# A change to a kernel

A Trainium2 kernel in raw Bass. Each change is traced through the code before it is run; then its result is given, and at the end why.

## The inputs

From the reference program:

~~~python
D_MODEL = 1024
BATCH = 1
SEQ = 1024
DEPTH = 1
DEC_BATCH = 8
DEC_SEQ = 1
PAST_LEN = 1024
PAGE_SIZE = 128
CHUNK = 128
A_GROUPS = 8
A_GROUP_DIM = 64
A_WIDTH = A_GROUPS * A_GROUP_DIM
HEAD_DIM = 64
HEADS_PER_GROUP = 4
DILATION_GROUPS = ((128, 1), (512, 4), (2048, 16))
N_DGROUPS = len(DILATION_GROUPS)
B_QK_WIDTH = N_DGROUPS * HEADS_PER_GROUP * HEAD_DIM
B_OUT_WIDTH = HEADS_PER_GROUP * HEAD_DIM
ROPE_THETA = 10000.0
IN_SPLITS = (A_WIDTH, 2 * A_WIDTH, 2 * A_WIDTH + B_QK_WIDTH, 2 * A_WIDTH + 2 * B_QK_WIDTH,
             2 * A_WIDTH + 3 * B_QK_WIDTH, 2 * A_WIDTH + 3 * B_QK_WIDTH + D_MODEL)
IN_WIDTH = 2 * A_WIDTH + 3 * B_QK_WIDTH + 2 * D_MODEL
N_EXPERT_GROUPS = 4
EXPERTS_PER_GROUP = 8
N_EXPERTS = N_EXPERT_GROUPS * EXPERTS_PER_GROUP
TOP_K = 2
D_EXPERT = 512
MOE_BLOCK = 128
EPS = 1e-6
kernel_name = 'gated_gmlp_dilated_swa_hiermoe_step'
~~~

The reference program's inputs, by name, type and shape:

~~~text
x_prompt: float32 [1, 1024, 1024]
x_sample: float32 [8, 1, 1024]
cache_kv_g0: float32 [1, 8, 128, 2, 4, 64]
cache_kv_g1: float32 [1, 8, 512, 2, 4, 64]
cache_kv_g2: float32 [1, 8, 1024, 2, 4, 64]
norm1_g: float32 [1, 1024]
w_in: float32 [1, 1024, 5376]
b_in: float32 [1, 5376]
a_ln_g: float32 [1, 512]
a_ln_b: float32 [1, 512]
w_spatial: float32 [1, 8, 128, 128]
b_spatial: float32 [1, 8, 128]
w_a_proj: float32 [1, 512, 1024]
w_b_proj: float32 [1, 256, 1024]
w_o: float32 [1, 1024, 1024]
norm2_g: float32 [1, 1024]
w_group_router: float32 [1, 1024, 4]
b_group_router: float32 [1, 4]
w_expert_router: float32 [1, 1024, 32]
b_expert_router: float32 [1, 32]
w_gate: float32 [1, 32, 1024, 512]
w_up: float32 [1, 32, 1024, 512]
w_down: float32 [1, 32, 512, 1024]
final_norm_g: float32 [1024]
~~~

## The kernel

This version passes the check below. Parts that the changes do not touch are left out, as marked.

~~~python
from contextlib import ExitStack, contextmanager
import numpy as np
import concourse.bass as bass
from concourse import mybir
from concourse.alu_op_type import AluOpType as ALU
ACT = mybir.ActivationFunctionType
F32 = mybir.dt.float32
F32R = mybir.dt.float32r
I32 = mybir.dt.int32
X = mybir.AxisListType.X
P = 128
D = 1024
KD = D // P
SEQ = 1024
NS = 8
TOK = SEQ + NS
NT = SEQ // P
TILES = NT + 1
PAST = 1024
AW = 512
NG = 3
# ... lines 22 to 25 left out
H = 4
DH = 64
HW = H * DH
# ... lines 29 to 31 left out
NE = 32
# ... lines 33 to 39 left out
CW = 256
# ... lines 41 to 44 left out
ZW = COL_GB + D
CHUNKS = []
for _g in range(NG):
    CHUNKS += [("v", _g, COL_V + _g * HW), ("q", _g, COL_Q + _g * HW), ("k", _g, COL_K + _g * HW)]
    if _g < 2:
        CHUNKS.append(("va", _g, COL_VA + _g * CW))
CHUNKS += [("u", i, COL_U + i * CW) for i in range(2)]
NC1 = len(CHUNKS)
for _i in range(4):
    CHUNKS += [("ga", _i, COL_GA + _i * CW), ("gb", _i, COL_GB + _i * CW)]
NCH = len(CHUNKS)
TC = 344
NTC = TOK // TC
STEPS = []
# ... lines 59 to 67 stand in the diff
ATT = [(g, j) for g in range(NG) for j in range(NT)]
ATT_AT = [FIRST_STEP[4 * g + 3] + 1 + j for g, j in ATT]
AT_STEP = {s: a for a, s in enumerate(ATT_AT)}
def rows(t):
    return P if t < NT else NS
def has_prev(g, j):
# ... lines 74 to 88 stand in the diff
    if g == 1:
        return ap.rearrange("(f p r) c -> p r f c", p=P, r=4)
    return ap.rearrange("(p r) c -> p r c", r=NT)
# ... lines 92 to 96 left out
    return ap.rearrange("(i r) c -> r i c", r=NT)[t]
def keeps(g, t):
    return t < NT and t * P >= SEQ - KEEP[g]
# ... lines 100 to 105 stand in the diff
        front = []
        def sem(name):
            front.append(nc.alloc_semaphore(name))
            return front[-1]
        def sem_b(name):
            return ctx.enter_context(nc.semaphore(name))
        def scratch(name, shape, dt=F32):
            return nc.dram_tensor(name, shape, dt, kind="Internal").ap()
        att_d = scratch("att_records", (NG, TOK, AR))
        v_d = scratch("v_rows", (NG, SEQ, HW))
        new_d = scratch("sample_qkv", (NG * 3, NS, HW))
# ... lines 117 to 123 left out
        class Region:
            def __init__(self, at, end=top):
                self.at, self.end = at, end
            def __call__(self, name, shape, dt=F32):
                size = int(np.prod(shape[1:])) * 4
                t = nc.alloc_sbuf_tensor_at(name, shape, dt, offset=self.at)
                self.at += (size + 31) // 32 * 32
                assert self.at <= self.end, (name, self.at, self.end)
                return t
        keep = Region(base)
        ident = keep("ident", [P, P])
# ... lines 135 to 138 left out
        bcol = keep("bias_columns", [P, ZW // P])
# ... lines 140 to 145 left out
        hh = r0("h_T_hi", [P, KD, TOK], F32R)
        hl = r0("h_T_lo", [P, KD, TOK], F32R)
# ... lines 148 to 153 left out
        def bank(i):
            return psum[:, i, :]
        def chain_of(eng, s):
            n = [0]
            def link(ins):
                n[0] += 1
                ins.then_inc(s, 1)
                eng.wait_ge(s, n[0])
            return link
# ... lines 163 to 167 left out
        kv_p = [out[2 + g].rearrange("l b s two h e -> (l b s) two (h e)") for g in range(NG)]
        kv_s = [out[5 + g].rearrange("l b s two h e -> (l b s) two (h e)") for g in range(NG)]
        v_chunk = out[8].rearrange("l b s c -> (l b s) c")
        r1 = Region(r1_at)
        va = r1("va", [P, TILES, AW])
# ... lines 173 to 193 stand in the diff
        rx = Region(r1_at, u_at)
        junk = rx("square_junk", [P, D])
        brows = rx("bias_rows", [ZW // P, P])
# ... lines 197 to 200 left out
        s_bcol = sem("bias_columns_ready")
# ... lines 202 to 209 left out
        s_b = [sem(f"bias_chunk_in{i}") for i in range(2)]
        s_cs = sem("cos_sin_in")
        s_wh = sem("w_hi_ready")
        s_wl = sem("w_lo_ready")
# ... lines 214 to 223 stand in the diff
        s_ln = sem("va_moments_ready")
        s_sc = sem("scores_ready")
        s_sb = sem("scores_masked")
# ... lines 227 to 230 left out
        s_pTb = sem("prob_T_half1")
        s_pv = sem("values_weighted")
        s_rec = sem("record_ready")
# ... lines 234 to 263 stand in the diff
            return n // 4 + 1
        with nc.Block() as block:
            @block.sync
            def _(sp):
# ... lines 268 to 270 left out
                    sp.dma_start(xin[0:rows(t), t % 3, :], x_rows[t]).then_inc(s_x[t % 3], 16)
                def load_chunk(c):
                    kind, _, col = CHUNKS[c]
# ... lines 274 to 282 stand in the diff
                sp.dma_start(g1row[:], a["norm1_g"][0].partition_broadcast(P)).then_inc(s_const, 16)
                sp.dma_start(ident[:], a["c_ident"]).then_inc(s_const, 16)
                sp.dma_start(brows[:], a["b_in"][0].rearrange("(j p) -> j p", p=P)).then_inc(s_const, 16)
                load_x(1)
# ... lines 287 to 321 stand in the diff
                    if g:
                        sp.wait_ge(s_pv, NT * g)
                    dst = vg[:].rearrange("p (r f) c -> p r f c", f=2) if g == 1 else vg[:]
                    sp.dma_start(dst, gather_rows(v_d[g], g)).then_inc(s_vg, 16)
                def store_record(n):
                    g, j = ATT[n]
                    sp.wait_ge(s_rec, n + 1)
                    sp.dma_start(perm_rows(att_d[g, 0:SEQ], g, j), rec[:, n % 4, :]) \
                      .then_inc(s_recd[n % 4], 16)
                for i in range(NSTEP + 3):
                    if i + 3 < TILES:
                        load_x(i + 3)
                    c = STEPS[i][0] if i < NSTEP else None
                    if i < NSTEP and i == FIRST_STEP[c]:
                        if 1 <= c and c + 1 <= NC1:
                            load_chunk(c + 1)
# ... lines 338 to 380 stand in the diff
                    r = rows(t)
                    act.wait_ge(s_hT, t + 1)
                    for half in range(2):
                        src = bank(3 + 2 * (t % 2) + half).rearrange("p (k q) -> p k q", k=4)[:, :, 0:r]
                        nc.scalar.copy(hh[:, 4 * half:4 * half + 4, t * P:t * P + r], src).then_inc(s_hh, 1)
                def norm_root(t):
# ... lines 387 to 393 left out
                    nc.scalar.activation(ss[0:r, t:t + 1], ss[0:r, t:t + 1], ACT.Sqrt, scale=1.0 / D,
                                         bias=eps[0:r, :]).then_inc(s_sq, 1)
# ... lines 396 to 400 left out
                nc.scalar.copy(bcol[:], bank(0)[:, 0:ZW // P]).then_inc(s_bcol, 1)
                def split_hi(c):
                    act.wait_ge(s_w[c % 2], 16 * (c // 2 + 1))
                    if c >= 2:
                        act.wait_ge(s_pj, FIRST_STEP[c - 1])
# ... lines 406 to 413 left out
                for i in range(NSTEP + 3):
# ... lines 415 to 418 left out
                    if i < NSTEP and i == SPLIT_AT[STEPS[i][0]]:
                        split_hi(STEPS[i][0] + 1)
                    if i < NSTEP and CHUNKS[STEPS[i][0]][0] == "u":
# ... lines 422 to 440 stand in the diff
                        nc.scalar.copy(probT[:, 0:H, :].rearrange("p a q -> p (a q)"), bank(5)).then_inc(s_pTa, 1)
                    if i in AT_STEP:
# ... lines 443 to 446 left out
                        for h in range(H):
                            e = nc.scalar.activation(prob[:, h, k0:2 * P], prob[:, h, k0:2 * P], ACT.Exp,
                                                     bias=rec[:, b % 4, HW + h:HW + h + 1],
                                                     accum_out=rec[:, b % 4, HW + H + h:HW + H + h + 1])
                        e.then_inc(s_ex, 1)
                    if i >= 1 and i - 1 < NSTEP and CHUNKS[STEPS[i - 1][0]][0] == "va":
                        c, t, _ = STEPS[i - 1]
                        half = va[0:rows(t), t, CHUNKS[c][1] * CW:(CHUNKS[c][1] + 1) * CW]
                        act.wait_ge(s_z, DPOS[i - 1] + 1)
                        nc.scalar.activation(half, half, ACT.Gelu_apprx_tanh).then_inc(s_gelu, 1)
            @block.vector
            def _(dve):
# ... lines 459 to 477 left out
                def norm_rows(t):
# ... lines 479 to 484 left out
                    nc.vector.scalar_tensor_tensor(xr, xr, rs, g1row[0:r, :], ALU.mult, ALU.mult).then_inc(s_hn, 1)
# ... lines 486 to 492 left out
                for i in range(NSTEP + 3):
                    if i + 3 < TILES:
                        norm_rows(i + 3)
                    if i < NSTEP and i == SPLIT_AT[STEPS[i][0]]:
                        split_lo(STEPS[i][0] + 1)
                    if i in DPOS:
                        c, t, _ = STEPS[i]
# ... lines 500 to 528 stand in the diff
                        nc.vector.tensor_copy(rec[:, b % 4, 0:HW], bank(7)[:, 0:HW]).then_inc(s_rec, 1)
                    if i >= 1 and i - 1 in AT_STEP:
                        b = AT_STEP[i - 1]
# ... lines 532 to 535 left out
                    if i in AT_STEP:
# ... lines 537 to 547 left out
                        for pair in range(2):
                            src = bank(3 + pair).rearrange("p (h k) -> p h k", h=2)[:, :, k0:2 * P]
                            nc.vector.scalar_tensor_tensor(
                                prob[:, pair:H:2, k0:2 * P], src, SCALE,
                                m.to_broadcast([P, 2, 2 * P - k0]), ALU.mult, ALU.add).then_inc(s_sb, 1)
# ... lines 553 to 564 left out
            def _(pe):
                pe.wait_ge(s_const, 16 * 3)
                nc.tensor.transpose(bank(0)[:, 0:ZW // P], brows[:], ident[0:ZW // P, 0:ZW // P]).then_inc(s_bT, 1)
                def norm_T(t):
# ... lines 569 to 572 left out
                    for k in range(KD):
                        dst = bank(3 + 2 * (t % 2) + k // 4)[:, (k % 4) * P:(k % 4) * P + r]
# ... lines 575 to 583 left out
                def project(i):
                    c, t, j = STEPS[i]
                    kind, g, _ = CHUNKS[c]
                    if i < TILES:
                        pe.wait_ge(s_hl, 2 * (i + 1))
                    if i == 0:
                        pe.wait_ge(s_bcol, 1)
                    if i == FIRST_STEP[c]:
# ... lines 592 to 594 left out
                    for k in range(KD):
                        H_, L_ = wh[:, c % 2, k], wl[:, c % 2, k]
                        if kind == "u":
                            dst = bank(i % 2)[:, 0:TC]
# ... lines 599 to 604 stand in the diff
                            trio = ((xs[0], H_), (xs[0], L_), (xs[1], H_))
                        for n, (st, mv) in enumerate(trio):
                            m = nc.tensor.matmul(dst, st, mv, start=(k == 0 and n == 0),
                                                 stop=(k == KD - 1 and n == 2))
                    m.then_inc(s_pj, 1)
                for i in range(NSTEP + 3):
                    if i < NSTEP:
# ... lines 612 to 625 stand in the diff
                        g, j = ATT[b]
                        pe.wait_ge(s_pTa, b + 1)
                        if j == 0:
# ... lines 629 to 641 left out
                    if i >= 1 and i - 1 in AT_STEP:
# ... lines 643 to 649 left out
                        for h in range(H):
                            m = nc.tensor.transpose(bank(5)[:, h * P:(h + 1) * P], prob[:, h, P:2 * P], ident[:])
                            if has_prev(g, j):
                                m = nc.tensor.transpose(bank(6)[:, h * P:(h + 1) * P], prob[:, h, 0:P], ident[:])
                        m.then_inc(s_pT, 1)
                    if i in AT_STEP:
# ... lines 656 to 662 stand in the diff
                            hp = slice(DH * (h % 2), DH * (h % 2) + DH)
                            keys = kT[hp, h // 2, j * P - P + k0:(j + 1) * P]
                            m = nc.tensor.matmul(bank(3 + h % 2)[:, (h // 2) * 2 * P + k0:(h // 2 + 1) * 2 * P],
                                                 qT[hp, h // 2, j * P:(j + 1) * P], keys, start=True, stop=True)
                        m.then_inc(s_sc, 1)
        kc = Region(r1b_at)("cached_kv", [P, NS, 2 * HW])
        e_at = r1b_at + 4 * TOK * 4
        sal = nc.alloc_sbuf_tensor_at("s_a_T_lo", [P, 4, TOK], F32R, offset=u_at)
# ... lines 671 to 810 left out
        def gate_logits(act, steps):
            for s in steps:
# ... lines 813 to 816 left out
                nc.scalar.copy(glo[:, f % 2, j * TC:(j + 1) * TC], gate_bank(s)).then_inc(s_gl, 1)
# ... lines 818 to 826 left out
        def unit_hi(act, u):
# ... lines 828 to 830 left out
            nc.scalar.copy(abh[:, u % 2, 0:proj_k(u)], abr[:, 0:proj_k(u)]).then_inc(s_abh, 1)
# ... lines 832 to 839 left out
        with nc.Block() as block:
            @block.sync
            def _(sp):
                sp.dma_start(wsp[:], a["w_spatial"][0].rearrange("g t s -> t g s")).then_inc(s_mc, 16)
                sp.dma_start(causal[:], a["c_causal_T"]).then_inc(s_mc, 16)
                sp.dma_start(lng[:], a["a_ln_g"][0].partition_broadcast(P)).then_inc(s_mc, 16)
                sp.dma_start(lnb[:], a["a_ln_b"][0].partition_broadcast(P)).then_inc(s_mc, 16)
                bs = a["b_spatial"][0].rearrange("(m two) t -> two m t", two=2)
                for two in range(2):
                    sp.dma_start(bsb[64 * two:64 * two + 64], bs[two].partition_broadcast(64)).then_inc(s_mc, 16)
                with nc.allow_non_contiguous_dma(reason="eight single elements each"):
                    sp.dma_start(w00[:], a["w_spatial"][0, :, 0, 0:1].rearrange("g o -> o g")[0]
                                 .partition_broadcast(NS)).then_inc(s_mc, 16)
                    sp.dma_start(b00[:], a["b_spatial"][0, :, 0:1].rearrange("g o -> o g")[0]
                                 .partition_broadcast(NS)).then_inc(s_mc, 16)
                caches = [a[f"cache_kv_g{g}"][0].rearrange("b (s d) two h e -> s b d (two h e)", d=d)[:, :, 0, :]
                          for g, d in enumerate(DIL)]
                def load_group(g):
# ... lines 858 to 860 left out
                    sp.dma_start(qb[:].rearrange("p b c -> p (b c)"),
                                 new_d[3 * g].rearrange("b c -> (b c)").partition_broadcast(P)).then_inc(s_qb, 16)
# ... lines 863 to 866 left out
                def load_wo(c):
                    if c >= 2:
                        sp.wait_ge(s_wol, c - 1)
                    sp.dma_start(raw[:, c % 2], wo_v[:, :, c * CW:(c + 1) * CW]).then_inc(s_wo[c % 2], 16)
# ... lines 871 to 874 left out
                sp.dma_start(v_chunk, va[0:NS, NT, :]).then_inc(s_vno, 16)
                load_gate_chunk(sp, 4)
                sp.wait_ge(s_vno, 16)
                for g in range(NG):
# ... lines 879 to 881 left out
                    for h in range(H):
                        sp.dma_start(att_d[g, SEQ:TOK, h * DH:(h + 1) * DH],
                                     us[h:h + 1, :, h * DH:(h + 1) * DH]).then_inc(s_uso, 16)
# ... lines 885 to 889 left out
                sp.wait_ge(s_uso, 16 * 6 * NG)
# ... lines 891 to 907 left out
            @block.gpsimd
            def _(pool):
                pool.wait_ge(s_mc, 16 * 8)
                for t in range(TILES):
# ... lines 912 to 918 stand in the diff
                        pool.wait_ge(s_oc, t - 1)
                    pool.dma_start(cmb[:, t % 2], att_d[:, t * P:(t + 1) * P, :].rearrange("g t c -> t g c")) \
                        .then_inc(s_cm[t % 2], 16)
                pool.wait_ge(s_sa, TILES)
                for t in range(NT):
                    load_records(t)
                    if t == 4:
                        pool.wait_ge(s_ss, NG)
                        pool.dma_start(new[:], new_d.rearrange("n b c -> b n c")).then_inc(s_new, 16)
                pool.wait_ge(s_uso, 16 * 6 * NG)
                for n in range(2):
                    pool.dma_start(st6[:, n, 0:NG, :], stat_d[:, n].rearrange("g (b h) -> b g h", h=H)) \
                        .then_inc(s_scu, 16)
                pool.wait_ge(s_oc, NT - 1)
                pool.dma_start(cmb[0:NS, 0, :, 0:HW], att_d[:, SEQ:TOK, 0:HW].rearrange("g b c -> b g c")) \
                    .then_inc(s_scu, 16)
            @block.scalar
            def _(act):
                nc.scalar.activation(mv[:, 0:NT, 1], mv[:, 0:NT, 1], ACT.Sqrt, bias=eps[:]).then_inc(s_sd, 1)
                nc.scalar.activation(mv[0:NS, NT, 1:2], mv[0:NS, NT, 1:2], ACT.Sqrt,
                                     bias=eps[0:NS, :]).then_inc(s_sd, 1)
# ... lines 940 to 982 left out
                for half in range(2):
                    nc.scalar.copy(sah[:, 2 * half:2 * half + 2, :], uT[:, 2 * half:2 * half + 2, :]).then_inc(s_sah, 1)
                    gate_logits(act, LAST[1 + half:2 + half])
                gate_logits(act, LAST[3:])
                def wo_hi(c):
                    act.wait_ge(s_wo[c % 2], 16 * (c // 2 + 1))
                    nc.scalar.copy(woh[:, c], raw[:, c % 2]).then_inc(s_woh, 1)
                for s, (u, n, j) in enumerate(GS):
# ... lines 991 to 997 left out
                    nc.scalar.activation(x_, x_, ACT.Sigmoid, bias=bcol[:, f:f + 1]).then_inc(s_sg, 1)
            @block.vector
            def _(dve):
# ... lines 1001 to 1005 left out
                for t in range(TILES):
                    r = rows(t)
                    nc.vector.tensor_scalar(va[0:r, t, :], va[0:r, t, :], mv[0:r, t, 0:1], mv[0:r, t, 1:2],
                                            ALU.subtract, ALU.mult).then_inc(s_nv, 1)
                split_lo_chunk(dve, 1)
                dve.wait_ge(s_mc, 16 * 8)
                for half in range(2):
                    dve.wait_ge(s_wsT, half + 1)
                    nc.vector.tensor_tensor(wsT[:, 4 * half:4 * half + 4, :],
                                            bank(6 + half).rearrange("p (g t) -> p g t", g=4),
                                            causal[:].unsqueeze(1).to_broadcast([P, 4, P]),
                                            ALU.mult).then_inc(s_wsm, 1)
# ... lines 1018 to 1063 left out
                def combine(t):
# ... lines 1065 to 1104 left out
                    else:
                        link(red)
                        vs = new[:].rearrange("p (g w) c -> p g w c", g=NG)
                        for g in range(NG):
# ... lines 1109 to 1111 left out
                            add = nc.vector.tensor_tensor(ocm[0:NS, :], ocm[0:NS, :], vs[:, g, 2, :], ALU.add)
# ... lines 1113 to 1145 left out
                for s, (u, n, j) in enumerate(GS):
# ... lines 1147 to 1150 left out
                    dst = mrg[:, 2 * (u // 2) + n, j * TC:(j + 1) * TC]
# ... lines 1152 to 1164 left out
            def _(pe):
# ... lines 1166 to 1173 left out
                for t in range(NT):
# ... lines 1175 to 1177 left out
                    for g in range(8):
                        dst = bank(t % 2)[64 * (g % 2):64 * (g % 2) + 64, (g // 2) * P:(g // 2 + 1) * P]
# ... lines 1180 to 1436 left out
        with nc.Block() as block:
            @block.sync
            def _(sp):
# ... lines 1440 to 1504 left out
            def _(pool):
                for buf in (1, 0):
                    pool.wait_ge(s_wop, TILES - buf)
                    pool.memset(xg[:, buf], 0.0).then_inc(s_xz, 1)
                pool.wait_ge(s_xz, 2)
                for i in range(2):
                    pool.wait_ge(s_h2o[i], 16 * len(range(i, TILES, 2)))
                pool.wait_ge(s_tb, 1)
                count = pool.alloc_register("awaited_count")
                def gather(b, buf):
                    if later(b, 2):
                        pool.wait_ge(s_xT, b - 1)
                    if later(b, 1):
                        pool.wait_ge(s_xg, 16 * b)
                    if later(b, 2):
                        nc.gpsimd.tensor_copy(idx[:], tab[:, bass.ds(b, 1)]).then_inc(s_ix, 1)
                        pool.reg_mov(count, b - 1)
                        pool.wait_ge(s_ix, 1)
                        pool.wait_ge(s_ix, count)
                    pool.indirect_dma_start(xg[:, buf], None, h2_d[:, :],
                                            bass.IndirectOffsetOnAxis(ap=idx[:] if later(b, 2) else tab[:, b:b + 1],
                                                                      axis=0),
                                            bounds_check=TOK - 1, oob_is_err=False).then_inc(s_xg, 16)
                def scatter(b):
                    if later(b, 1):
                        pool.wait_ge(s_yo, 16 * b)
                    nc.gpsimd.tensor_copy(odx[:], tab[:, bass.ds(b + NBMAX, 1)]).then_inc(s_ox, 1)
                    pool.reg_mov(count, b + 1)
                    pool.wait_ge(s_ox, 1)
                    pool.wait_ge(s_ox, count)
                    pool.reg_mov(count, 2 * b + 2)
                    pool.wait_ge(s_ox, 1)
                    pool.wait_ge(s_y, count)
                    pool.indirect_dma_start(ys_d[:, :], bass.IndirectOffsetOnAxis(ap=odx[:], axis=0),
                                            yb[:], None, bounds_check=2 * TOK - 1,
                                            oob_is_err=False).then_inc(s_yo, 16)
                def body(b, even, odd):
                    gather(b + 1, 1 - odd)
                    if later(b, 2):
                        scatter(b - 2)
                gather(0, 0)
                last2 = over_blocks(pool, body)
                scatter(last2)
                scatter(last2 + 1)
                pool.wait_ge(s_xg, 16 * last2 + 48)
                pool.wait_ge(s_yo, 16 * last2 + 32)
            @block.scalar
            def _(act):
# ... lines 1553 to 1557 left out
                def root(t):
# ... lines 1559 to 1563 left out
                    nc.scalar.activation(ss[0:r, t:t + 1], ss[0:r, t:t + 1], ACT.Sqrt, scale=1.0 / D,
                                         bias=eps[0:r, :]).then_inc(s_sq5, 1)
# ... lines 1566 to 1645 left out
                for i, t in enumerate(ORDER):
# ... lines 1647 to 1656 left out
                    nc.scalar.activation(ss[0:r, t:t + 1], ss[0:r, t:t + 1], ACT.Sqrt, scale=1.0 / D,
                                         bias=eps[0:r, :]).then_inc(s_sq8, 1)
            @block.vector
            def _(dve):
# ... lines 1661 to 1883 left out
            def _(pe):
# ... lines 1885 to 1915 left out
                def ranks(t):
                    dst = rank_bank(t)[:, 0:NE]
# ... lines 1918 to 1998 left out
                def down(b, halves=range(2), last=False):
# ... lines 2000 to 2005 left out
                    for u in halves:
# ... lines 2007 to 2010 left out
                        at = u if last else 4 + u
# ... lines 2012 to 2037 left out
                for n, t in enumerate(BY_PE):
# ... lines 2039 to 2042 left out
                    for half in range(2):
                        cols = slice(512 * half, 512 * half + 512)
                        dst = bank(2 * (n % 2) + half)
# ... lines 2046 to 2095 left out
~~~

## The check

Each version is built for the chip and then run in the instruction-level simulator with its race detector on. The run must end, and the outputs must be finite and agree with the reference within bounds. A version can fail by a data race, a semaphore race, a deadlock, NaN or inf, wrong values, a read of memory that it has not written, or a refusal by the build. The simulator fills memory that was never written with NaN and refuses most reads of bytes that still belong to an earlier tile.

## Change 1, to the kernel above

~~~diff
--- before.py
+++ after.py
@@ -59,9 +59,12 @@
 for _c in range(NC1):
     if CHUNKS[_c][0] == "u":
         STEPS += [(_c, n, j) for n in range(2) for j in range(NTC)]
+    elif CHUNKS[_c][0] in "qk":
+        STEPS += [(_c, n, j) for j in range(3) for n in range(2)]
     else:
         STEPS += [(_c, t, 0) for t in range(TILES)]
 NSTEP = len(STEPS)
+TJ = ((0, 352), (352, 704), (704, TOK))
 FIRST_STEP = [min(i for i, s in enumerate(STEPS) if s[0] == c) for c in range(NC1)]
 FIRST_STEP.append(NSTEP)
 SPLIT_AT = [FIRST_STEP[c] + (6 if c == 0 else 1) for c in range(NC1)]
@@ -74,15 +77,6 @@
     return (g == 0 and j > 0) or (g == 1 and j % 2 == 1)
 def token_cols(t):
     return slice(t * P, t * P + rows(t))
-def place_cols(ap, g, t):
-    if g == 0:
-        return ap[:, :, t * P:(t + 1) * P]
-    n = 4 if g == 1 else NT
-    return ap.rearrange("p a (r i) -> p a r i", r=n)[:, :, :, t * P // n:(t + 1) * P // n]
-def by_residue(ap, g):
-    if g == 0:
-        return ap
-    return ap.rearrange("p a (i r) -> p a r i", r=4 if g == 1 else NT)
 def gather_rows(ap, g):
     if g == 0:
         return ap.rearrange("(j p) c -> p j c", p=P)
@@ -100,6 +94,17 @@
 def kept_rows(ap, g, t):
     first = t * P - (SEQ - KEEP[g])
     return ap[first:first + P]
+KEPT_COLS = [[7], [2 * n + 1 for n in range(4)], list(range(NT))]
+TURNS = []
+for _g in range(NG):
+    TURNS += [(FIRST_STEP[4 * _g + 3] + 1 + _n, _g, _t) for _n, _t in enumerate([None] + KEPT_COLS[_g])]
+TURN_AT = {at: n for n, (at, _, _) in enumerate(TURNS)}
+KEPT_POS = {n: m for m, n in enumerate(n for n, (_, _, t) in enumerate(TURNS) if t is not None)}
+COS_AT = 6
+def turned_rows(ap, g, n):
+    if g == 0:
+        return ap
+    return ap.rearrange("(i r) c -> r i c", r=4 if g == 1 else NT)[KEPT_COLS[g].index(n)]
 def build(nc, a, out):
     ctx = ExitStack()
     with ctx:
@@ -173,21 +178,24 @@
         u_at = r1.at
         uT = r1("u_T", [P, 4, TOK])
         r1b_at = r1.at
-        qT = r1("q_T", [P, 2, SEQ])
-        kT = r1("k_T", [P, 2, SEQ])
+        qT = r1("q_T", [P, 2, TOK])
+        kT = r1("k_T", [P, 2, TOK])
         vg = r1("v_group", [P, NT, HW])
         vn = r1("v_natural", [P, 4, HW])
-        cs = r1("cos_sin", [P, TILES, 2 * DH])
         brow = r1("bias_row", [P, 2, CW])
+        cs = Region(r1.at, r1.at + 12288)("cos_sin", [P, TILES, 2, 2 * DH])
+        cosT, sinT = uT[:, 2], uT[:, 3]
         prob = r1("prob", [P, H, 2 * P])
         probT = r1("prob_T", [P, 2 * H, P])
         rec = r1("record", [P, 4, AR])
         mask = r1("mask_band", [P, 2 * P])
         mask2 = r1("mask_residues", [P, P])
         lnst = r1("ln_stats", [P, 16])
-        zr = r1("z_rows", [P, 2, HW])
-        rot = r1("rotated", [P, 3, HW])
-        ropet = r1("rope_term", [P, 2, HW])
+        zf = r1("z_features", [P, 3, 352])
+        zs = r1("z_halves_swapped", [P, 3, 352])
+        rot = r1("kept_key_rows", [P, 3, HW])
+        qks = r1("sample_q_k", [NS, 2, HW])
+        vsm = r1("sample_v", [NS, HW])
         rx = Region(u_at, r1b_at)
         xin = rx("x_in", [P, 3, D])
         g1row = rx("norm1_row", [P, D])
@@ -214,10 +222,16 @@
         s_pj = sem("projected")
         s_z = sem("z_rows_ready")
         s_fm = sem("feature_rows_ready")
-        s_rope = sem("rotated_ready")
-        s_rT = sem("rotated_transposed")
+        s_rp = sem("rotation_terms")
+        s_zs = [sem(f"halves_swapped{i}") for i in range(3)]
+        s_csT = sem("cos_sin_transposed")
+        s_cst = sem("cos_sin_T_ready")
+        s_rT = sem("keys_turned_back")
+        s_kr = sem("key_rows_ready")
+        s_qs = sem("sample_q_k_stored")
+        s_vs = sem("sample_v_stored")
         s_qk = sem("qk_T_ready")
-        s_ro = [sem(f"rotated_stored{i}") for i in range(3)]
+        s_ro = [sem(f"key_rows_stored{i}") for i in range(3)]
         s_vo = [sem(f"v_rows_stored{i}") for i in range(4)]
         s_vg = sem("v_group_in")
         s_gelu = sem("va_gelu_done")
@@ -234,30 +248,23 @@
         s_recd = [sem(f"record_stored{i}") for i in range(4)]
         s_dve = sem("vector_chain")
         s_pool = sem("pool_chain")
-        RING = [i for i, (c, t, _) in enumerate(STEPS)
-                if CHUNKS[c][0] in "qk" or (CHUNKS[c][0] == "v" and t == NT)]
-        RPOS = {s: n for n, s in enumerate(RING)}
-        def stores(i):
-            c, t, _ = STEPS[i]
-            kind, g, _ = CHUNKS[c]
-            if t == NT:
-                return 1 if kind == "q" else 2
-            return 1 if kind == "k" and keeps(g, t) else 0
-        def ring_stored(n):
-            return sum(stores(RING[m]) for m in range(n % 3, n + 1, 3))
         def v_stored(n):
             return sum(1 + keeps(m // NT, m % NT) for m in range(n % 4, n + 1, 4))
-        TRANSPOSED = [i for i in RING if STEPS[i][1] < NT and CHUNKS[STEPS[i][0]][0] in "qk"]
-        TPOS = {s: n for n, s in enumerate(TRANSPOSED)}
-        ROTATED = [i for i in RING if CHUNKS[STEPS[i][0]][0] in "qk"]
-        ROTPOS = {s: n for n, s in enumerate(ROTATED)}
-        EVICT_DVE = [i for i, s in enumerate(STEPS) if CHUNKS[s[0]][0] != "u"]
+        QK = [i for i, s in enumerate(STEPS) if CHUNKS[s[0]][0] in "qk"]
+        QPOS = {s: n for n, s in enumerate(QK)}
+        ADDED = [0]
+        for i in QK:
+            ADDED.append(ADDED[-1] + (2 if STEPS[i][2] == 2 else 1))
+        EVICT_DVE = [i for i, s in enumerate(STEPS) if CHUNKS[s[0]][0][0] == "v"]
         DPOS = {s: n for n, s in enumerate(EVICT_DVE)}
+        FPOS = {s: n for n, s in enumerate(i for i in range(NSTEP) if i not in DPOS)}
+        def bias_loads(c):
+            return sum(CHUNKS[n][0][0] == "v" for n in range(c % 2, c + 1, 2))
         def wait_evicted(eng, i):
             if i in DPOS:
                 eng.wait_ge(s_z, DPOS[i] + 1)
             else:
-                eng.wait_ge(s_fm, i - len(EVICT_DVE) + 1)
+                eng.wait_ge(s_fm, FPOS[i] + 1)
         def with_prev(n):
             return sum(has_prev(*ATT[m]) for m in range(n))
         def rec_stored(n):
@@ -274,9 +281,10 @@
                     if c >= 2:
                         sp.wait_ge(s_wl, c - 1)
                     sp.dma_start(raw[:, c % 2], w_in_v[:, :, col:col + CW]).then_inc(s_w[c % 2], 16)
-                    if c < NC1 and kind != "u":
-                        if c >= 2:
-                            sp.wait_ge(s_z, DPOS[FIRST_STEP[c - 1] - 1] + 1)
+                    if c < NC1 and kind[0] == "v":
+                        if bias_loads(c) > 1:
+                            old = max(n for n in range(c % 2, c, 2) if CHUNKS[n][0][0] == "v")
+                            sp.wait_ge(s_z, DPOS[FIRST_STEP[old + 1] - 1] + 1)
                         sp.dma_start(brow[:, c % 2, :], a["b_in"][0, col:col + CW].partition_broadcast(P)) \
                           .then_inc(s_b[c % 2], 16)
                 load_x(0)
@@ -287,35 +295,38 @@
                 sp.dma_start(raw[:, 0], w_in_v[:, :, CHUNKS[0][2]:CHUNKS[0][2] + CW]).then_inc(s_w[0], 16)
                 load_x(2)
                 sp.dma_start(raw[:, 1], w_in_v[:, :, CHUNKS[1][2]:CHUNKS[1][2] + CW]).then_inc(s_w[1], 16)
-                for c in range(2):
-                    sp.dma_start(brow[:, c], a["b_in"][0, CHUNKS[c][2]:CHUNKS[c][2] + CW].partition_broadcast(P)) \
-                      .then_inc(s_b[c], 16)
-                sp.dma_start(cs[:], a["c_rope"][0].rearrange("t p c -> p t c")).then_inc(s_cs, 16)
+                sp.dma_start(brow[:, 0], a["b_in"][0, CHUNKS[0][2]:CHUNKS[0][2] + CW].partition_broadcast(P)) \
+                  .then_inc(s_b[0], 16)
+                for w in range(2):
+                    for half in range(2):
+                        sp.dma_start(cs[:, :, w, DH * half:DH * half + DH],
+                                     a["c_rope"][0].rearrange("t p c -> p t c")[:, :, DH * w:DH * w + DH]) \
+                          .then_inc(s_cs, 16)
                 sp.dma_start(mask[:], a["c_mask"]).then_inc(s_mask, 16)
                 sp.dma_start(mask2[:], a["c_mask2"]).then_inc(s_mask, 16)
                 def store_rows(i):
                     c, t, _ = STEPS[i]
                     kind, g, _ = CHUNKS[c]
-                    if kind in "qk":
-                        if stores(i):
-                            sp.wait_ge(s_rope, ROTPOS[i] + 1)
-                    elif t == NT:
+                    if kind == "v":
                         sp.wait_ge(s_z, DPOS[i] + 1)
-                    if i in RPOS:
-                        s = RPOS[i] % 3
-                        which = "qkv".index(kind)
                         if t == NT:
-                            sp.dma_start(new_d[3 * g + which], rot[0:NS, s, :]).then_inc(s_ro[s], 16)
-                            if kind != "q":
-                                sp.dma_start(kv_s[g][:, which - 1], rot[0:NS, s, :]).then_inc(s_ro[s], 16)
-                        elif kind == "k" and keeps(g, t):
-                            sp.dma_start(kept_rows(kv_p[g][:, 0], g, t), rot[:, s, :]) \
-                              .then_inc(s_ro[s], 16)
-                    elif kind == "v":
-                        sp.wait_ge(s_z, DPOS[i] + 1)
-                        sp.dma_start(v_d[g, t * P:(t + 1) * P], vn[:, t % 4, :]).then_inc(s_vo[t % 4], 16)
-                        if keeps(g, t):
-                            sp.dma_start(kept_rows(kv_p[g][:, 1], g, t), vn[:, t % 4, :]).then_inc(s_vo[t % 4], 16)
+                            sp.dma_start(new_d[3 * g + 2], vsm[:]).then_inc(s_vs, 16)
+                            sp.dma_start(kv_s[g][:, 1], vsm[:]).then_inc(s_vs, 16)
+                        else:
+                            sp.dma_start(v_d[g, t * P:(t + 1) * P], vn[:, t % 4, :]).then_inc(s_vo[t % 4], 16)
+                            if keeps(g, t):
+                                sp.dma_start(kept_rows(kv_p[g][:, 1], g, t), vn[:, t % 4, :]) \
+                                    .then_inc(s_vo[t % 4], 16)
+                def store_turned(n):
+                    _, g, t = TURNS[n]
+                    sp.wait_ge(s_kr, n + 1)
+                    if t is None:
+                        for which in range(2):
+                            sp.dma_start(new_d[3 * g + which], qks[:, which, :]).then_inc(s_qs, 16)
+                        sp.dma_start(kv_s[g][:, 0], qks[:, 1, :]).then_inc(s_qs, 16)
+                    else:
+                        m = KEPT_POS[n]
+                        sp.dma_start(turned_rows(kv_p[g][:, 0], g, t), rot[:, m % 3, :]).then_inc(s_ro[m % 3], 16)
                 def load_values(g):
                     for t in range(NT - 4, NT):
                         sp.wait_ge(s_vo[t % 4], 16 * v_stored(NT * g + t))
@@ -338,43 +349,19 @@
                     if 2 <= i < NSTEP + 2:
                         store_rows(i - 2)
                         c2, t2, _ = STEPS[i - 2]
-                        if CHUNKS[c2][0] == "k" and t2 == 0:
+                        if CHUNKS[c2][0] == "k" and i - 2 == FIRST_STEP[c2]:
                             load_values(CHUNKS[c2][1])
+                    if i - 2 in TURN_AT:
+                        store_turned(TURN_AT[i - 2])
                     if i - 4 in AT_STEP:
                         store_record(AT_STEP[i - 4])
                 load_chunk(NC1 + 1)
                 for s in range(3):
-                    sp.wait_ge(s_ro[s], 16 * ring_stored(max(n for n in range(len(RING)) if n % 3 == s)))
+                    sp.wait_ge(s_ro[s], 16 * len(range(s, len(KEPT_POS), 3)))
+                sp.wait_ge(s_qs, 48 * NG)
+                sp.wait_ge(s_vs, 32 * NG)
                 for s in range(4):
                     sp.wait_ge(s_recd[s], 16 * rec_stored(max(n for n in range(len(ATT)) if n % 4 == s)))
-            @block.gpsimd
-            def _(pool):
-                link = chain_of(pool, s_pool)
-                for i in ROTATED:
-                    c, t, _ = STEPS[i]
-                    g, r, n = CHUNKS[c][1], rows(STEPS[i][1]), ROTPOS[i]
-                    slot = RPOS[i] % 3
-                    pool.wait_ge(s_z, DPOS[i] + 1)
-                    pool.wait_ge(s_cs, 16)
-                    z = zr[0:r, n % 2, :].rearrange("p (h e) -> p h e", h=H)
-                    cosb = cs[0:r, t, 0:DH].unsqueeze(1).to_broadcast([r, H, DH])
-                    sin_lo = cs[0:r, t, DH:DH + 32].unsqueeze(1).to_broadcast([r, H, 32])
-                    sin_hi = cs[0:r, t, DH + 32:2 * DH].unsqueeze(1).to_broadcast([r, H, 32])
-                    t0 = ropet[0:r, 0, :].rearrange("p (h e) -> p h e", h=H)
-                    t1 = ropet[0:r, 1, :].rearrange("p (h e) -> p h e", h=H)
-                    pool.tensor_tensor(t0, z, cosb, ALU.mult).then_inc(s_pool, 1)
-                    pool.tensor_tensor(t1[:, :, 0:32], z[:, :, 32:DH], sin_lo, ALU.mult).then_inc(s_pool, 1)
-                    pool.tensor_tensor(t1[:, :, 32:DH], z[:, :, 0:32], sin_hi, ALU.mult).then_inc(s_pool, 1)
-                    pool.wait_ge(s_pool, 3 * (n + 1))
-                    if RPOS[i] >= 3:
-                        old = RING[RPOS[i] - 3]
-                        if old in TPOS:
-                            pool.wait_ge(s_rT, TPOS[old] + 1)
-                        if ring_stored(RPOS[old]):
-                            pool.wait_ge(s_ro[slot], 16 * ring_stored(RPOS[old]))
-                    pool.tensor_tensor(rot[0:r, slot, :], ropet[0:r, 0, :], ropet[0:r, 1, :], ALU.add) \
-                        .then_inc(s_rope, 1)
-                    pool.wait_ge(s_rope, n + 1)
             @block.scalar
             def _(act):
                 def h_hi(t):
@@ -422,19 +409,45 @@
                         c, n, j = STEPS[i]
                         f = 2 * CHUNKS[c][1] + n
                         act.wait_ge(s_pj, i + 1)
-                        act.wait_ge(s_bcol, 1)
+                        act.wait_ge(s_qk, ADDED[-1] if f >= 2 else ADDED[-3])
                         nc.scalar.activation(uT[:, f, j * TC:(j + 1) * TC], bank(i % 2)[:, 0:TC],
                                              ACT.Gelu_apprx_tanh,
                                              bias=bcol[:, COL_U // P + f:COL_U // P + f + 1]).then_inc(s_fm, 1)
-                    if i >= 2 and i - 2 in TPOS:
-                        n = TPOS[i - 2]
-                        c, t, _ = STEPS[i - 2]
-                        dst = qT if CHUNKS[c][0] == "q" else kT
+                    if i in QPOS:
+                        c, n, j = STEPS[i]
+                        m = QPOS[i]
+                        w = TJ[j][1] - TJ[j][0]
+                        f = CHUNKS[c][2] // P + n
+                        act.wait_ge(s_pj, i + 1)
+                        if m == 0:
+                            act.wait_ge(s_bcol, 1)
+                        if m >= 3:
+                            act.wait_ge(s_qk, ADDED[m - 2])
+                        nc.scalar.activation(zf[:, m % 3, 0:w], bank(i % 2)[:, 0:w], ACT.Identity,
+                                             bias=bcol[:, f:f + 1]).then_inc(s_fm, 1)
+                        act.wait_ge(s_fm, FPOS[i] + 1)
+                        for q in range(4):
+                            to, of = slice(32 * q, 32 * q + 32), slice(32 * (q ^ 1), 32 * (q ^ 1) + 32)
+                            nc.scalar.dma_start(zs[to, m % 3, 0:w], zf[of, m % 3, 0:w]).then_inc(s_zs[m % 3], 16)
+                    if 0 <= i - 1 - COS_AT < 5:
+                        f = i - 1 - COS_AT
+                        w = min(2 * P, TOK - 2 * P * f)
+                        act.wait_ge(s_csT, f + 1)
+                        nc.scalar.copy(cosT[:, 2 * P * f:2 * P * f + w], bank(2)[:, 0:w]).then_inc(s_cst, 1)
+                        nc.scalar.copy(sinT[:, 2 * P * f:2 * P * f + w], bank(2)[:, 2 * P:2 * P + w]).then_inc(s_cst, 1)
+                    if i - 1 in TURN_AT:
+                        n = TURN_AT[i - 1]
+                        _, g, t = TURNS[n]
                         act.wait_ge(s_rT, n + 1)
-                        g = CHUNKS[c][1]
-                        nc.scalar.copy(place_cols(dst[:], g, t),
-                                       by_residue(bank(2)[:, 0:2 * P].rearrange("p (a q) -> p a q", a=2), g)) \
-                            .then_inc(s_qk, 1)
+                        if t is None:
+                            if g:
+                                act.wait_ge(s_qs, 48 * g)
+                            nc.scalar.copy(qks[:].rearrange("p w c -> p (w c)"), bank(2)[0:NS, :]).then_inc(s_kr, 1)
+                        else:
+                            m = KEPT_POS[n]
+                            if m >= 3:
+                                act.wait_ge(s_ro[m % 3], 16 * (m // 3))
+                            nc.scalar.copy(rot[:, m % 3, :], bank(2)[:, 0:HW]).then_inc(s_kr, 1)
                     if i >= 1 and i - 1 in AT_STEP:
                         b = AT_STEP[i - 1]
                         act.wait_ge(s_pT, b + 1)
@@ -500,29 +513,47 @@
                         kind, g, _ = CHUNKS[c]
                         r = rows(t)
                         dve.wait_ge(s_pj, i + 1)
-                        dve.wait_ge(s_b[c % 2], 16 * (c // 2 + 1))
-                        if kind in "qk":
-                            if ROTPOS[i] >= 2:
-                                dve.wait_ge(s_rope, ROTPOS[i] - 1)
-                            dst = zr[0:r, ROTPOS[i] % 2, :]
-                        elif kind == "va":
+                        dve.wait_ge(s_b[c % 2], 16 * bias_loads(c))
+                        if kind == "va":
                             dst = va[0:r, t, g * CW:(g + 1) * CW]
                         elif t < NT:
                             if NT * g + t >= 4:
                                 dve.wait_ge(s_vo[t % 4], 16 * v_stored(NT * g + t - 4))
                             dst = vn[:, t % 4, :]
                         else:
-                            if RPOS[i] >= 3:
-                                old = RING[RPOS[i] - 3]
-                                if old in TPOS:
-                                    dve.wait_ge(s_rT, TPOS[old] + 1)
-                                if ring_stored(RPOS[old]):
-                                    dve.wait_ge(s_ro[RPOS[i] % 3], 16 * ring_stored(RPOS[old]))
-                            dst = rot[0:r, RPOS[i] % 3, :]
+                            if g:
+                                dve.wait_ge(s_vs, 32 * g)
+                            dst = vsm[:]
                         nc.vector.tensor_tensor(dst, bank(i % 2)[0:r, 0:CW], brow[0:r, c % 2, :],
                                                 ALU.add).then_inc(s_z, 1)
                     if i + 2 < TILES:
                         h_lo(i + 2)
+                    if i - 2 in QPOS:
+                        c, n, j = STEPS[i - 2]
+                        kind, g, _ = CHUNKS[c]
+                        m = QPOS[i - 2]
+                        t0, t1 = TJ[j]
+                        z, y = zf[:, m % 3, 0:t1 - t0], zs[:, m % 3, 0:t1 - t0]
+                        to = (qT if kind == "q" else kT)[:, n, :]
+                        if m == 0:
+                            dve.wait_ge(s_cst, 10)
+                        dve.wait_ge(s_fm, FPOS[i - 2] + 1)
+                        dve.wait_ge(s_zs[m % 3], 64 * (m // 3 + 1))
+                        nc.vector.tensor_tensor(z, z, cosT[:, t0:t1], ALU.mult).then_inc(s_rp, 1)
+                        nc.vector.tensor_tensor(y, y, sinT[:, t0:t1], ALU.mult).then_inc(s_rp, 1)
+                        dve.wait_ge(s_rp, 2 * m + 2)
+                        wp = min(t1, SEQ) - t0
+                        if g == 0:
+                            parts = (to[:, t0:t0 + wp], z[:, 0:wp], y[:, 0:wp])
+                        else:
+                            nr = 4 if g == 1 else NT
+                            parts = (to[:, 0:SEQ].rearrange("p (r i) -> p r i", r=nr)[:, :, t0 // nr:(t0 + wp) // nr],
+                                     z[:, 0:wp].rearrange("p (i r) -> p r i", r=nr),
+                                     y[:, 0:wp].rearrange("p (i r) -> p r i", r=nr))
+                        nc.vector.tensor_tensor(*parts, ALU.add).then_inc(s_qk, 1)
+                        if j == 2:
+                            nc.vector.tensor_tensor(to[:, SEQ:TOK], z[:, wp:wp + NS], y[:, wp:wp + NS],
+                                                    ALU.add).then_inc(s_qk, 1)
                     if i >= 2 and i - 2 in AT_STEP:
                         b = AT_STEP[i - 2]
                         dve.wait_ge(s_pv, b + 1)
@@ -599,6 +630,12 @@
                             xs = (hh[:, k, j * TC:(j + 1) * TC], hl[:, k, j * TC:(j + 1) * TC])
                             H_, L_ = H_[:, t * P:(t + 1) * P], L_[:, t * P:(t + 1) * P]
                             trio = ((H_, xs[0]), (H_, xs[1]), (L_, xs[0]))
+                        elif kind in "qk":
+                            t0, t1 = TJ[j]
+                            dst = bank(i % 2)[:, 0:t1 - t0]
+                            xs = (hh[:, k, t0:t1], hl[:, k, t0:t1])
+                            H_, L_ = H_[:, t * P:(t + 1) * P], L_[:, t * P:(t + 1) * P]
+                            trio = ((H_, xs[0]), (H_, xs[1]), (L_, xs[0]))
                         else:
                             dst = bank(i % 2)[0:rows(t), 0:CW]
                             xs = (hh[:, k, token_cols(t)], hl[:, k, token_cols(t)])
@@ -612,14 +649,31 @@
                         project(i)
                     if i + 2 < TILES:
                         norm_T(i + 2)
-                    if i >= 2 and i - 2 in TPOS:
-                        n = TPOS[i - 2]
-                        pe.wait_ge(s_rope, ROTPOS[i - 2] + 1)
+                    if 0 <= i - COS_AT < 5:
+                        f = i - COS_AT
+                        pe.wait_ge(s_cs, 64)
+                        if f:
+                            pe.wait_ge(s_cst, 2 * f)
+                        for t in range(2 * f, min(2 * f + 2, TILES)):
+                            rt = rows(t)
+                            for w in range(2):
+                                at = 2 * P * w + P * (t - 2 * f)
+                                m = nc.tensor.transpose(bank(2)[:, at:at + rt], cs[0:rt, t, w, :], ident[0:rt, 0:rt])
+                        m.then_inc(s_csT, 1)
+                    if i in TURN_AT:
+                        n = TURN_AT[i]
+                        _, g, t = TURNS[n]
+                        pe.wait_ge(s_qk, 16 * (g + 1))
                         if n:
-                            pe.wait_ge(s_qk, n)
+                            pe.wait_ge(s_kr, n)
                         for pair in range(2):
-                            m = nc.tensor.transpose(bank(2)[:, pair * P:(pair + 1) * P],
-                                                    rot[:, RPOS[i - 2] % 3, pair * P:(pair + 1) * P], ident[:])
+                            if t is None:
+                                for w, of in enumerate((qT, kT)):
+                                    m = nc.tensor.transpose(bank(2)[0:NS, HW * w + P * pair:HW * w + P * pair + P],
+                                                            of[:, pair, SEQ:TOK], ident[:])
+                            else:
+                                m = nc.tensor.transpose(bank(2)[:, pair * P:(pair + 1) * P],
+                                                        kT[:, pair, t * P:(t + 1) * P], ident[:])
                         m.then_inc(s_rT, 1)
                     if i >= 2 and i - 2 in AT_STEP:
                         b = AT_STEP[i - 2]
@@ -656,7 +710,7 @@
                         b = AT_STEP[i]
                         g, j = ATT[b]
                         k0 = 0 if has_prev(g, j) else P
-                        pe.wait_ge(s_qk, 2 * NT * (g + 1))
+                        pe.wait_ge(s_qk, 16 * (g + 1))
                         if b:
                             pe.wait_ge(s_sb, 2 * b)
                         for h in range(H):
@@ -912,7 +966,7 @@
                     r = rows(t)
                     pool.wait_ge(s_nv, t + 1)
                     pool.tensor_tensor(va[0:r, t, :], va[0:r, t, :], lng[0:r, :], ALU.mult).then_inc(s_pool, 1)
-                    pool.wait_ge(s_pool, 3 * len(ROTATED) + t + 1)
+                    pool.wait_ge(s_pool, t + 1)
                     pool.tensor_tensor(va[0:r, t, :], va[0:r, t, :], lnb[0:r, :], ALU.add).then_inc(s_vn, 1)
                 def load_records(t):
                     if t >= 2:
~~~

### Trace

1. Hunks in order.
 - STEPS: q/k chunks become 6 feature-major steps (j outer, n inner); `TJ` added.
 - `place_cols`/`by_residue` removed; `KEPT_COLS`, `TURNS`, `TURN_AT`, `KEPT_POS`, `COS_AT`, `turned_rows` added.
 - Buffers: `qT`/`kT` widened to TOK; `cs` laid over `prob`; `cosT`/`sinT` are uT[:,2] and uT[:,3]; `zf`, `zs`, `qks`, `vsm` added; `zr`, `ropet` removed.
 - Semaphores: s_rp, s_zs, s_csT, s_cst, s_kr, s_qs, s_vs added, s_rope removed.
 - Tables: QK, ADDED, FPOS, `bias_loads`.
 - SP: bias loads, cs loads, stores, final waits. Pool block of phase 1 removed.
 - ACT: bias eviction, half-swapping DMAs, cos/sin copies, key-row copies.
 - DVE: v eviction, rotation. PE: q/k projection, cs transposes, turn transposes in bank 2, s_qk thresholds.
 - Phase 2: the s_pool count.

2. Step numbers. Chunks are v0 q0 k0 va0 v1 q1 k1 va1 v2 q2 k2 u0 u1, with FIRST_STEP 0, 9, 15, 21, 30, 39, 45, 51, 60, 69, 75, 81, 87 and NSTEP 93. Attention runs at 22–29, 52–59, 82–89. Turns run at 22–23, 52–56, 82–90. The last SP store of a turn is at i=92, inside range(96).

3. s_qk counts. Each q/k chunk adds 1 for each of four steps and 2 for each j=2 step, so 8. A group gives 16, matching `pe.wait_ge(s_qk, 16 * (g + 1))`; the total is 48.

4. Does cosT/sinT overwrite live data? uT starts at u_at, where xin (bytes 0–12288) and g1row (12288–16384) lie. cosT is 8256–12384, sinT 12384–16512, so they hit xin slot 2 and g1row. The last tile, 8, is transposed by PE `norm_T(i + 2)` at i=6, which stands above `if 0 <= i - COS_AT < 5` in the same iteration. ACT writes only after `act.wait_ge(s_csT, f + 1)`; the Trainium skill's tensor page says matmuls complete in program order, so every PE read of xin is over. g1row's reader is DVE `norm_rows(8)` at i=5, which the printed `.then_inc(s_hn, 1)` signals. The wait on it in norm_T is in omitted lines, but PE reads that result, so it must be there for the passing code.

5. When does uT[:,2:4] return to its own use? u1 (f=2,3) starts at 87 and waits `ADDED[-1]`=48. DVE's cos and sin products precede the adds behind `dve.wait_ge(s_rp, 2 * m + 2)`, so 48 covers all reads. u0 (f=0,1) touches other bytes; its wait is 44, met by DVE iteration 80. No cycle: DVE 80 needs only ACT work for step 78.

6. cs over prob. cs is 9·2·128·4 = 9216 bytes: prob 0–4096, probT 4096–8192, and part of rec slot 0. Its readers are PE transposes at i=6..10. prob's first printed write is at DVE i=22, on scores that PE issues after those transposes; probT follows a PE transpose too. Is all of cs written? Four DMAs give 64, and PE waits 64. The overlap closes on PE order, as far as printed.

7. Cos transposes. f=0..3 fill bank 2 columns 0–255 (cos) and 256–511 (sin). f=4 takes t=8, 8 rows, outputs at columns 0 and 256; ACT copies w=8. cosT columns 0–1031 are all written. PE waits `s_cst, 2 * f` before reuse. ACT runs these at i=7..11, reaching s_cst=10, which DVE needs at i=11 for m=0. ACT at i=11 has m=2, so it has no s_qk wait. No cycle.

8. Projection. `dst` is [128, 352] or [128, 328], inside a 2 KiB bank. Stationary is a 128-column weight slice, moving is hh/hl tokens, the form the u branch uses. Bank reuse goes through wait_evicted, whose FPOS equals the order of ACT's s_fm increments, one per q/k or u step. The call itself is in omitted lines.

9. ACT bias and swap. f = col/128 + n selects the bias column, and bcol was written earlier by ACT with an s_bcol wait at m=0. Four DMAs of 32 partitions swap 32-row blocks: q^1 exchanges the halves of each head. Before, t1[0:32] was z[32:64]·sin_lo, so the sign is in the table; the transposed table is repeated for two heads. The values agree.

10. Slots m%3. ACT's own `s_fm` wait precedes the DMAs. DVE waits `64 * (m // 3 + 1)`: 4·16 per use, last value 768. ACT refills for m≥3 after ADDED[m-2], the count through step m-3: m=3 waits 1, m=18 waits ADDED[16]=20, m=35 waits ADDED[33]=43. DVE emits that one iteration earlier. DVE consumed s_zs before its increments, so the DMA reads of zf are ordered too. One set of four is in flight per semaphore.

11. Rotation shapes. Group 1: 352/4 gives ranges 0:88, 88:176, 176:256. Group 2: 0:44, 44:88, 88:128. j=2 has wp=320 and sample columns 320:328. Both SBUF inputs start at partition 0, so the quadrant warning does not apply.

12. Does DVE overwrite qT/kT while PE reads? Group 1 writes begin at DVE i=41, after DVE consumed the scores of 29; turn transposes at 22–23 precede those on PE. Group 2 at 71 follows 59 likewise. Closed.

13. Turns. PE waits s_kr n before rewriting bank 2; the first turn follows s_qk=16, which follows s_cst=10. Sample transpose: [128,8] with a full identity to [8,128], four disjoint column blocks, q at 0 and k at 256, matching qks. Kept tiles: group 1 columns r·256+128 are tiles 1,3,5,7, rows `(i r)` with r=4; group 2 tile r, r=8. rot slot waits 16·(m//3); 13 stores in all, and the final waits match. qks: three DMAs, 48 per group. At i=22 DVE issues the last adds before waiting on scores, so PE's turn does not block it.

14. Bias rows. bias_loads is 1, 1, 2, 2, 3 for c=0, 3, 4, 7, 8. Reload at c=4 waits s_z through step 8, at c=7 through step 29, at c=8 through step 38. Correct. vsm waits 32·g against two DMAs per group.

15. Removed Pool block. s_pool now starts phase 2 at 0, and `t + 1` agrees with the printed increments.

16. Space. Added: 64 + 8448 + 2048 + 1024 = 11584; removed: 4608 + 2048 + 2048 = 8704; net +2880. r1 comes to 95400 with rec at 264 columns. hh and hl are 66048; raw, wh and wl, if two slots each, 49152. That is 210600 against about 208 KiB, with 704 for ident and bcol and small omitted buffers inside 2392. The limit `top`, `base` and those buffers are not printed, so this stays a risk, not a finding. The semaphore total likewise cannot be formed.

17. Weighing. No fault follows from a printed line. The riskiest new access is ACT's write of cosT/sinT over xin and g1row, closed by the s_csT wait after norm_T(8) on PE. Residual doubt is the SBUF limit and omitted lines. Forecast: the version passes.

Verdict before the run: it passes the check (chance of passing: 76 in 100).

### Result

The version passed the check.

## Why change 1 passed

A near version deadlocked:

~~~text
DeadlockException: Deadlock detected!
simulate(): machine quiescent with 41 timeline(s) still parked — deadlock:
  core 0 I-1161: parked on SemWait { wait: SyncWait { sync_type: semaphore, id: 129, ant_name: Some("cos_sin_T_ready"), wait_mode: sem_ge_imm, wait_value: Some(10), wait_reg: None }, receive_overhead_ns: 11 }
  core 0 I-152: parked on SemWait { wait: SyncWait { sync_type: semaphore, id: 131, ant_name: Some("key_rows_ready"), wait_mode: sem_ge_imm, wait_value: Some(1), wait_reg: None }, receive_overhead_ns: 0 }
[cut]
~~~

From that version to this one:

~~~diff
--- before.py
+++ after.py
@@ -101,5 +101,5 @@
 TURN_AT = {at: n for n, (at, _, _) in enumerate(TURNS)}
 KEPT_POS = {n: m for m, n in enumerate(n for n, (_, _, t) in enumerate(TURNS) if t is not None)}
-COS_AT = 7
+COS_AT = 6
 def turned_rows(ap, g, n):
     if g == 0:
~~~

The tightest place is the join between the cos/sin copies and the first rotation. DVE's first rotation, at i=11, stands behind `dve.wait_ge(s_cst, 10)`. In ACT's loop the q/k branch comes before the cos/sin copies, and from m=3, which is i=12, it waits `act.wait_ge(s_qk, ADDED[m - 2])`, here 1. That 1 comes only from DVE's first add, behind the wait for 10.

`COS_AT = 6` puts ACT's five copy pairs at i=7 to 11. At i=11 the step is m=2, which has no s_qk wait, so s_cst reaches 10 before ACT meets that wait.

With `COS_AT = 7` the pairs fall at i=8 to 12. After i=11 s_cst is 8; at i=12 ACT waits for s_qk 1 before the fifth pair, while DVE waits for s_cst 10 before the first add. The message shows the DVE side: I-1161 parked on `cos_sin_T_ready` for 10. I-152, parked on `key_rows_ready` for 1, is likely SP in `store_turned`, stalled downstream. ACT's own wait is not in the shown part of the message and follows from the code.

The rule is from the code: each engine's list runs in order, so a wait ahead of the increment it indirectly needs closes a cycle.

The trace in hindsight. The forecast was right. Step 7 decided it: copies at i=7..11, and "ACT at i=11 has m=2, so it has no s_qk wait. No cycle." Step 17 ranked another access as riskiest, but the deciding one had been closed.

Step 16 is false: "Added: 64" should be 128, since `qT` and `kT` each grow by 64 bytes; so 11584 should be 11648 and the net +2880 should be +2944. "r1 comes to 95400" should be 94400 with the same 264-column record, so 210600 should be 209600 and "inside 2392" should be about 3,200.

Step 4 guessed at norm_T's omitted wait, step 8 rested on the omitted eviction call, and step 16 on unseen limits. The pass settles, for the build and simulator, the space and semaphore doubts and the overlays; the chip was not run.

To carry over. When table preparation is spread over loop iterations beside a ring whose reuse waits on the table's consumer, check that the last preparation copy stands, in its engine's order, before the first ring-reuse wait.
